# A change to a kernel

A Trainium2 kernel in Tile for eight cores. Each change is traced through the code before it is run; then its result is given, and at the end why.

## The inputs

From the reference program:

~~~python
D_MODEL = 1024
BATCH = 1
SEQ = 256
DEPTH = 2
N_MEM = 256
HEAD_DIM = 64
MIX_WIDTH = 3 * D_MODEL // 4
MIX_HEADS = MIX_WIDTH // HEAD_DIM
MEM_WIDTH = D_MODEL - MIX_WIDTH
MEM_HEADS = 4
MEM_HEAD_DIM = MEM_WIDTH // MEM_HEADS
DECAY_LORA = 64
AAA_LORA = 64
GATE_LORA = 128
LORA_TOTAL = DECAY_LORA + AAA_LORA + GATE_LORA
RWKV_COLS = 3 * MIX_WIDTH + LORA_TOTAL
CHUNK = 128
GMLP_GROUPS = MIX_HEADS
D_FF = 11 * D_MODEL // 4
N_EXPERTS = 8
TOP_K = 2
N_A = (DEPTH + 1) // 2
N_B = DEPTH // 2
RMS_EPS = 1e-6
GN_EPS = 64e-5
LN_EPS = 1e-5
kernel_name = "hybrid_rwkv7_gmlp_memxattn_moe"
_drawn_inputs = setup_float32
def setup_float32(seed: int = 0) -> dict:
    key = jax.random.key(0)
    ks = iter(jax.random.split(key, 40))
    nrm = lambda shape, scale: jax.random.normal(next(ks), shape, jnp.float32) * scale
    gain = lambda shape: 1.0 + nrm(shape, 0.02)
    d = D_MODEL
    return {
        "x": nrm((BATCH, SEQ, d), 1.0),
        "mem": nrm((BATCH, N_MEM, d), 1.0),
        "mem_norm_g": gain((d,)),
        "norm1_g": gain((DEPTH, d)),
        "w_kv_mem": nrm((DEPTH, d, 2 * MEM_WIDTH), d ** -0.5),
        "w_out": nrm((DEPTH, d, d), d ** -0.5),
        "norm2_g": gain((DEPTH, d)),
        "rwkv_w_in": nrm((N_A, d, RWKV_COLS + MEM_WIDTH), d ** -0.5),
        "rwkv_mu": jax.random.uniform(next(ks), (N_A, RWKV_COLS), jnp.float32, 0.0, 1.0),
        "rwkv_w0": jax.random.uniform(next(ks), (N_A, MIX_WIDTH), jnp.float32, -5.0, -0.5),
        "rwkv_w2": nrm((N_A, DECAY_LORA, MIX_WIDTH), 0.5 * DECAY_LORA ** -0.5),
        "rwkv_a0": nrm((N_A, MIX_WIDTH), 0.1),
        "rwkv_a2": nrm((N_A, AAA_LORA, MIX_WIDTH), AAA_LORA ** -0.5),
        "rwkv_g2": nrm((N_A, GATE_LORA, MIX_WIDTH), GATE_LORA ** -0.5),
        "rwkv_k_k": 0.85 + nrm((N_A, MIX_WIDTH), 0.05),
        "rwkv_k_a": 1.0 + nrm((N_A, MIX_WIDTH), 0.05),
        "rwkv_r_k": nrm((N_A, MIX_HEADS, HEAD_DIM), 0.1),
        "rwkv_lnx_w": gain((N_A, MIX_WIDTH)),
        "rwkv_lnx_b": nrm((N_A, MIX_WIDTH), 0.02),
        "ffn_w_gu": nrm((N_A, d, 2 * D_FF), d ** -0.5),
        "ffn_w_down": nrm((N_A, D_FF, d), D_FF ** -0.5),
        "gmlp_w_in": nrm((N_B, d, 2 * MIX_WIDTH + MEM_WIDTH), d ** -0.5),
        "gmlp_v_ln_g": gain((N_B, MIX_WIDTH)),
        "gmlp_v_ln_b": nrm((N_B, MIX_WIDTH), 0.02),
        "gmlp_w_s": nrm((N_B, GMLP_GROUPS, CHUNK, CHUNK), 0.5 * CHUNK ** -0.5),
        "gmlp_b_s": 1.0 + nrm((N_B, GMLP_GROUPS, CHUNK), 0.02),
        "moe_router": nrm((N_B, d, N_EXPERTS), d ** -0.5),
        "moe_w_gu": nrm((N_B, N_EXPERTS, d, 2 * D_FF), d ** -0.5),
        "moe_w_down": nrm((N_B, N_EXPERTS, D_FF, d), D_FF ** -0.5),
        "final_norm_g": gain((d,)),
    }
def setup_float32(seed=0):
    import zlib
    import numpy as np
    out = dict(_drawn_inputs(seed))
    spreads = {}
    factors = {'mem_norm_g': 3.955,
     'gmlp_v_ln_g': 78.681,
     'gmlp_v_ln_b': 64.0,
     'final_norm_g': 25.167,
     'rwkv_lnx_w': 9.791,
     'rwkv_lnx_b': 9.857,
     'gmlp_b_s': 24.333,
     'norm2_g': 4.217}
    for name, (base, spread) in spreads.items():
        noise = np.random.default_rng([zlib.crc32(name.encode()), seed]).standard_normal(out[name].shape)
        drawn = base * np.exp(spread * noise) if base else spread * noise
        out[name] = __import__('jax').numpy.asarray(drawn.astype(out[name].dtype))
    for name, factor in factors.items():
        out[name] = (out[name] * factor).astype(out[name].dtype)
    return out
def setup_inputs():
    return {k: jnp.asarray(v).astype(jnp.bfloat16) for k, v in setup_float32(0).items()}
~~~

## The kernel

This version passes the check below. Parts that the changes do not touch are left out, as marked.

~~~python
import math
import concourse.bass as bass
from concourse import mybir
from concourse.kernels.custom_comms import mesh
A = mybir.AluOpType
AF = mybir.ActivationFunctionType
BF = mybir.dt.bfloat16
F32 = mybir.dt.float32
FR = mybir.dt.float32r
FH = mybir.dt.float16
AX = mybir.AxisListType
RG = [list(range(8))]
ALL = ("core_a", "core_b", "hbm")
CW = math.exp(-0.5)
def input_shard_spec():
    return {
        "w_out": (None, None, ALL),
        "ffn_w_down": (None, None, ALL),
        "moe_w_gu": (None, ALL, None, None),
        "moe_w_down": (None, ALL, None, None),
    }
def kernel(tc, ins, outs):
# ... lines 23 to 29 left out
    th_v = pid_v % 2
    pid_a = act.partition_id()
    rp_a = pid_a % 6
    EN = mybir.EngineType
    DI = mybir.DependencyInfo(mybir.DependencyClass.Sync, mybir.DependencyReason.DATA)
    with tc.sbuf_pool(name="sb", bufs=1) as sb, tc.psum_pool(name="pp", bufs=5) as pp, tc.manual_schedule(
        engines={EN.Activation, EN.SP}
    ):
        cur = [sb]
        cmB = tc.sbuf_pool(name="sbB", bufs=1)
        B = cmB.__enter__()
        def S(shape, dt, name, tag=None, pool=None):
            return (pool or cur[0]).tile(shape, dt, name=name, tag=tag or name)
        def P(name, dt=F32, tag="ps"):
            n = 512 if dt in (F32, FR) else 1024
            if tag == "ps":
                return pp.tile([128, n], dt, name=name, tag="ps")
            return pp.tile([128, n], dt, name=name, tag=tag, bufs=2 if tag == "pm" else 1)
        def mm(out, lhsT, rhs, start=True, stop=True):
            return pe.matmul(out, lhsT=lhsT, rhs=rhs, start=start, stop=stop, skip_group_check=True)
        def after(inst, *others):
            for o in others:
                tc.add_manual_dep(inst.ins, o.ins.name, DI, reason="pace")
            return inst
# ... lines 54 to 56 left out
        def aff(out, in_, pattern, base, cm, op, fill=0.0):
            pool.affine_select(out=out, in_=in_, pattern=pattern, base=base, channel_multiplier=cm, compare_op=op, fill=fill)
# ... lines 59 to 65 left out
        wv = S([128, 8, 2, 128], BF, "wv", pool=B)
# ... lines 67 to 70 left out
        def warm(n, *insts, w=512):
            out = []
            for _ in range(n):
                i = mm(pw[:, 0:w], wrm[:, 0:128], wrm[:, 0:w])
                out.append(i)
                if insts:
                    after(i, *insts)
            return out
        rowsG = S([16, 128], BF, "rowsG")
        rowsA = S([6, 128], BF, "rowsA")
        rowsB = S([4, 128], BF, "rowsB")
        rowsC = S([38, 128], BF, "rowsC")
# ... lines 83 to 99 left out
        def winload(j):
            sp.dma_start(out=win[j][:], in_=wsrc[:, :, bass.ds(rp * 128 + 768 * j, 128)])
# ... lines 102 to 106 left out
        wq0 = S([128, 8, 64], BF, "wq0", pool=B)
# ... lines 108 to 142 left out
        wq1 = S([128, 8, 64], FH, "wq1")
# ... lines 144 to 149 left out
        def load_mgu(i):
            j, h = i // 2, i % 2
            sl = slice(2816 * h + 256 * j, 2816 * h + 256 * j + 256)
            t = mgu[h, j] = S([128, 8, 256], BF, "mgu%d_%d" % (h, j), tag="mg%d" % i, pool=sb)
            return sp.dma_start(out=t[:], in_=mgs[:, :, sl])
        def load_wdn():
            for r in range(8):
                sp.dma_start(out=wdn[:, r, 0:2, :], in_=dsrc[r, 0:256].rearrange("(j p) c -> p j c", p=128))
            sp.dma_start(out=wdn[0:96, :, 2, :], in_=dsrc[:, 256:352].rearrange("r p c -> p r c"))
        def load_l1():
            for j in (1, 0):
                sp.dma_start(out=gw[:, :, j, :].bitcast(BF), in_=gwsrc[:, :, bass.ds(rp * 128 + 768 * j, 128)])
            sp.dma_start(out=wq1[:].bitcast(BF), in_=gwsrc[:, :, bass.ds(hq * 64 + 1536, 64)])
            sp.dma_start(out=ws_sb[:], in_=ins["gmlp_w_s"][0].rearrange("g t s -> t g s")[:, bass.ds(rp * 2, 2), :])
            sp.dma_start(out=bs_sb[:], in_=ins["gmlp_b_s"][0, bass.ds(rp * 2, 2), :])
            sp.dma_start(out=rt_sb[:], in_=ins["moe_router"][0, bass.ds(pid * 128, 128), :])
            sp.dma_start(out=wo[:, 1], in_=wosrc[1])
# ... lines 167 to 169 left out
        def prefetch(n, *insts):
            for _ in range(n):
                if nmg[0] < lim[0]:
                    d = load_mgu(nmg[0])
                    nmg[0] += 1
                    if insts:
                        after(d, *insts)
# ... lines 177 to 188 left out
        maskB = S([128, 4, 128], BF, "maskB", pool=B)
        bdr = S([128, 128], FR, "bdr")
# ... lines 191 to 208 left out
        iop = S([128, 2], F32, "iop")
# ... lines 210 to 217 left out
        cols = {}
        def mkcol(nm, rows, n, tag, *deps):
            pr = P("pr" + nm, BF, tag=tag)
            after(pe.transpose(pr[:, 0:n], rows[:], ident[0:n, 0:n]), *deps)
            c = S([128, n], F32, "col" + nm, pool=sb)
            dve.tensor_copy(out=c[:], in_=pr[:, 0:n])
            return c
        colG = mkcol("G", rowsG, 16, "pm")
        colA = colB = colC = None
        def C(i):
            if i < 16:
                return colG[:, i : i + 1]
            if 48 <= i < 53:
                return colA[:, i - 48 : i - 47]
            if 53 <= i < 57:
                return colB[:, i - 53 : i - 52]
            if 57 <= i < 60:
                return colC[:, i - 22 : i - 21]
            if i < 48:
                return colC[:, i - 16 : i - 15]
            return colC[:, i - 28 : i - 27]
        c1 = S([128, 16], F32, "c1")
        D = lambda i: c1[:, i : i + 1]
# ... lines 241 to 243 left out
        nT = S([128, 8, 256], FH, "nT")
        sx = S([128, 2], F32, "sx")
        pm = S([128, 5, 256], F32, "pm")
        xjk = pm[:, 0:2, :].rearrange("p a t -> p (a t)").bitcast(BF)
        i_nt = []
        for a in range(2):
            act.activation(xjk, x_sb[:, a, :], AF.Square, accum_out=sx[:, a : a + 1])
        def xT(a, k0, kn, eng):
            px_ = P("pxt", BF)
            ts = slice(a * 128, a * 128 + 128)
            for k in range(kn):
                pe.transpose(px_[:, k * 128 : k * 128 + 128], x_sb[:, a, (k0 + k) * 128 : (k0 + k) * 128 + 128], ident[:])
            if eng is dve:
                i_nt.append(dve.tensor_mul(
                    out=nT[:, k0 : k0 + kn, ts], in0=px_[:, 0 : kn * 128].rearrange("p (k t) -> p k t", t=128),
                    in1=colG[:, k0 : k0 + kn].unsqueeze(2).to_broadcast([128, kn, 128])))
            else:
                for k in range(kn):
                    act.activation(nT[:, k0 + k, ts], px_[:, k * 128 : k * 128 + 128], AF.Copy, scale=colG[:, k0 + k : k0 + k + 1])
        onesr = S([128, 128], FR, "onesr", pool=sb)
        pjs, pps = {}, {}
        def proj_mm(i, kk=range(8)):
            if 0 in kk:
                pps[i] = P("proj")
            ps = pps[i]
            for k in kk:
                w = win[i][:, k, :] if i < 3 else win45[:, k, (i - 3) * 128 : (i - 2) * 128]
                last = mm(ps[:, 0:256], w, nT[:, k, :], k == 0, k == 7)
            return last
        def rsq_cols(src, nm):
            a_ = S([128, 2], F32, nm + "a")
            dve.tensor_scalar(out=a_[:], in0=src, scalar1=1.0 / 1024, scalar2=1e-6, op0=A.mult, op1=A.add)
            b_ = S([128, 2], F32, nm + "b")
            pool.tensor_tensor(out=b_[:], in0=a_[:], in1=mhalf[:], op=A.pow)
            return b_
        def bcast_cols(b_, nm, tag):
            dg = S([128, 2, 128], FR, nm + "dg", tag="n_dg")
            for a in range(2):
                dve.tensor_scalar(out=dg[:, a, :], in0=ident[:], scalar1=b_[:, a : a + 1], scalar2=None, op0=A.mult)
            if nm == "rsx":
                proj_mm(3, range(4))
            p_ = P(nm + "p", tag=tag)
            mm(p_[:, 0:256], onesr[:], dg[:].rearrange("p a t -> p (a t)"))
            if nm == "rsx":
                proj_mm(3, range(4, 8))
            o = S([128, 256], F32, nm + "o", pool=sb if nm == "rsm" else None)
            act.copy(out=o[:], in_=p_[:, 0:256])
            return o
        xT(0, 0, 8, dve)
        dve.tensor_copy(out=onesr[:], in_=onesb[:])
        xT(1, 0, 4, act)
        rsx_b = rsq_cols(sx[:], "rsx")
        xT(1, 4, 4, dve)
        warm(5)
        pmo = P("pmo", BF, tag="pm")
        for a in range(2):
            pe.transpose(pmo[:, a * 128 : a * 128 + 128], mo_sb[:, a, :], ident[:])
        sqo = S([128, 256], BF, "sqo")
        act.activation(sqo[:], pmo[:, 0:256], AF.Square)
        rsx = bcast_cols(rsx_b, "rsx", "ps")
        colA = mkcol("A", rowsA, 6, "pm")
        dve.tensor_scalar(out=c1[:, 0:5], in0=colA[:, 0:5], scalar1=-1.0, scalar2=1.0, op0=A.mult, op1=A.add)
        mto = S([128, 256], FH, "mto")
        act.activation(mto[:], pmo[:, 0:256], AF.Copy, scale=colA[:, 5:6])
# ... lines 308 to 310 left out
        stm = S([128, 2], F32, "stm")
        act.copy(out=stm[:], in_=psm[:, 0:2])
        memT = S([128, 8, 256], FH, "memT")
        stmg = S([128, 8, 2], F32, "stmg")
        def gather_part(dst, src, pattern="R p f -> S p R f"):
            mesh.tile_mesh_allgather_device(tc, dst, src, pattern, replica_groups=RG)
        with tc.collective(replica_groups=RG, shared_outs=[memT[:], stmg[:]], sems=2) as cc:
            i1 = cc.remote_dma_broadcast_einops(memT[:], mto[:], remote_sem=cc.sems[1], repeat="R p f -> S p R f")
            i2 = cc.remote_dma_broadcast_einops(stmg[:], stm[:], remote_sem=cc.sems[0], repeat="R p f -> S p R f")
            cc.wait_inc(cc.sems[1], i1, acquire=[memT[:]])
            cc.wait_inc(cc.sems[0], i2, acquire=[stmg[:]])
        r_, k_, v_, wa_, gd_ = [pm[:, i, :] for i in range(5)]
        wab = S([128, 256], FH, "wab")
        def proj_s(i):
            ps = pps[i]
            pjs[i] = B.tile([128, 256], F32, name="pjs", tag="pjs", bufs=2)
            dve.tensor_mul(out=pjs[i][:], in0=ps[:, 0:256], in1=rsx[:])
            if i in (1, 3):
                dve.tensor_scalar(out=pm[:, i, :], in0=pjs[i][:], scalar1=D(i), scalar2=None, op0=A.mult)
            else:
                act.activation(pm[:, i, :], pjs[i][:], AF.Copy, scale=D(i))
        def proj_l(i):
            return dve.scalar_tensor_tensor(out=pm[:, i, 1:256], in0=pjs[i][:, 0:255], scalar=C(48 + i), in1=pm[:, i, 1:256], op0=A.mult, op1=A.add)
        proj_s(3)
        proj_mm(1)
        colB = mkcol("B", rowsB, 4, "pm")
        proj_l(3)
        dve.tensor_scalar(out=c1[:, 5:9], in0=colB[:, 0:4], scalar1=0.5, scalar2=None, op0=A.mult)
        dve.tensor_copy(out=wab[64:128, :], in_=wa_[64:128, :])
        act.activation(wab[0:64, :], wa_[0:64, :], AF.Tanh)
        proj_s(1)
        dve.tensor_scalar(out=c1[:, 9:10], in0=c1[:, 8:9], scalar1=-1.0, scalar2=1.0, op0=A.mult, op1=A.add)
        proj_l(1)
        kkr = S([128, 256], F32, "kkr", tag="kkn")
        dve.tensor_scalar(out=kkr[:], in0=k_, scalar1=C(55), scalar2=None, op0=A.mult)
        sqk = S([128, 256], FR, "sqk")
        dve.tensor_mul(out=sqk[:], in0=kkr[:], in1=kkr[:])
        pz = P("pz")
        mm(pz[:, 0:256], wa2[:, 0:128], wab[:])
        mm(pz[:, 256:512], wa2[:, 128:256], wab[:])
        proj_mm(4)
        tw = S([128, 256], F32, "tw")
        act.activation(tw[:], pz[:, 0:256], AF.Tanh, scale=0.5, bias=D(5))
        ta = S([128, 256], F32, "ta")
        act.activation(ta[:], pz[:, 256:512], AF.Tanh, scale=0.5, bias=D(6))
        tw1 = tw
        dve.tensor_scalar(out=tw1[:], in0=tw[:], scalar1=1.0, scalar2=None, op0=A.add)
        t1 = S([128, 256], F32, "t1")
        pool.tensor_scalar(out=t1[:], in0=ta[:], scalar1=D(8), scalar2=D(9), op0=A.mult, op1=A.add)
        proj_s(4)
        cum = S([128, 256], F32, "cum")
        dve.tensor_tensor_scan(out=cum[:], data0=rst[:], data1=tw1[:], initial=0.0, op0=A.mult, op1=A.add)
        proj_l(4)
        tg = S([128, 256], F32, "tg")
        act.activation(tg[:], gd_, AF.Tanh, scale=0.5)
        act.preload_act_table_set("natural_log_exp_and_others")
        kp = S([128, 256], F32, "kp")
        pool.tensor_mul(out=kp[:], in0=t1[:], in1=k_)
        pk = P("pk")
        mm(pk[:, 0:256], bdr[:], sqk[:])
        rn = S([128, 256], F32, "rn")
        dve.tensor_scalar(out=rn[:], in0=pk[:, 0:256], scalar1=1e-24, scalar2=None, op0=A.max)
        cux = S([128, 256], F32, "cux", tag="gts")
        dve.tensor_sub(out=cux[:], in0=cum[:], in1=tw1[:])
        EW = S([128, 256], F32, "EW")
        EI = S([128, 256], F32, "EI")
        EX = S([128, 256], F32, "EX")
        act.activation(rn[:], rn[:], AF.Ln, scale=float(2**20))
        act.activation(rn[:], rn[:], AF.Exp, scale=-0.5, bias=l10[:])
        act.activation(EX[:], cux[:], AF.Exp, scale=-CW / 2)
        act.activation(EI[:], cum[:], AF.Exp, scale=CW / 2)
        proj_mm(0)
        i_pj = proj_mm(2)
        proj_s(0)
        act.activation(EW[:], cum[:], AF.Exp, scale=-CW / 2)
        ar = S([128, 2, 256], FR, "ar")
        al, rho = ar[:, 0, :], ar[:, 1, :]
        bn = S([128, 256], FR, "bn")
        ka = S([128, 256], FR, "ka")
        bt = S([128, 256], F32, "bt", tag="an")
        kkn = kkr
        dve.tensor_mul(out=kkn[:], in0=kkr[:], in1=rn[:])
        dve.tensor_mul(out=al, in0=kkn[:], in1=EX[:])
        dve.scalar_tensor_tensor(out=bt[:], in0=ta[:], scalar=1.0, in1=kkn[:], op0=A.add, op1=A.mult)
        dve.scalar_tensor_tensor(out=bn[:], in0=bt[:], scalar=-0.5, in1=EI[:], op0=A.mult, op1=A.mult)
        i_ka = dve.tensor_mul(out=ka[:], in0=kp[:], in1=EI[:])
        proj_l(0)
        proj_s(2)
        msum = S([128, 2], F32, "msum")
        dve.reduce_sum(out=msum[:], in_=stmg[:].rearrange("p r f -> p f r"), axis=AX.X)
        i_rho = pool.tensor_mul(out=rho, in0=r_, in1=EW[:])
        rsm_b = rsq_cols(msum[:], "rsm")
        prefetch(2, i_ka)
        UY = [S([128, 4, 128], FH, "UY%d" % h, tag="UY%d_0" % h) for h in range(2)]
        KR = [S([128, 4, 128], FH, "KR%d" % h) for h in range(2)]
        RK = [S([128, 2, 128], FH, "RK%d" % h) for h in range(2)]
        fl = "p i t -> p (i t)"
        pus, pkks, kps = [], [], {}
        def q_proj(l, src, wq, rsf=None):
            pq = P("pq", tag="pm")
            for k in range(8):
                mm(pq[0:64, 0:256], wq[:, k, :], src[:, k, :], k == 0, k == 7)
            qT = S([64, 128], FH, "qT%d" % l)
            sl = bass.ds(th_v * 128, 128)
            if rsf is None:
                dve.tensor_copy(out=qT[:], in_=pq[0:64, sl])
            else:
                dve.tensor_mul(out=qT[:], in0=pq[0:64, sl], in1=rsf[0:64, sl])
            return qT
        qT0 = q_proj(0, nT, wq0, rsx)
        kps["k"] = P("pkm", tag="pm")
        for h in range(2):
            for k in range(8):
                mm(kps["k"][0:64, h * 256 : h * 256 + 256], wk[:, k, h, :], memT[:, k, :], h == 0 and k == 0, k == 7)
        for h in range(2):
            hp = slice(64 * h, 64 * h + 64)
            pus.append(P("pu"))
            for a in range(2):
                ts = slice(a * 128, a * 128 + 128)
                mm(pus[h][:, a * 128 : a * 128 + 128], bn[hp, ts], al[hp, ts])
                mm(pus[h][:, 256 + a * 128 : 384 + a * 128], al[hp, ts], bn[hp, ts])
        for h in range(2):
            hp = slice(64 * h, 64 * h + 64)
            pkks.append(P("pkk"))
            for a in range(2):
                ts = slice(a * 128, a * 128 + 128)
                mm(pkks[h][:, a * 128 : a * 128 + 128], ka[hp, ts], al[hp, ts])
                mm(pkks[h][:, 256 + a * 128 : 384 + a * 128], bn[hp, ts], rho[hp, ts])
        XY = [[UY[h], S([128, 4, 128], FH, "UY%d_1" % h, tag=["win0", "win2"][h]), S([128, 4, 128], FH, "UY%d_2" % h, tag=["win1", "win45"][h])] for h in range(2)]
        def squaring(h, lev):
            nx = 1 + (lev % 2)
            xi = 0 if lev == 0 else 3 - nx
            X = XY[h][xi]
            if lev < 5:
                px = P("px")
                for a in range(2):
                    mm(px[:, a * 128 : a * 128 + 128], X[:, 2 + a, :], X[:, a, :])
                dve.tensor_copy(out=XY[h][nx][:, 0:2, :].rearrange(fl), in_=px[:, 0:256])
                if lev < 4:
                    py = P("py")
                    for a in range(2):
                        mm(py[:, a * 128 : a * 128 + 128], X[:, a, :], X[:, 2 + a, :])
                    act.copy(out=XY[h][nx][:, 2:4, :].rearrange(fl), in_=py[:, 0:256])
        dve.tensor_mul(out=UY[0][:].rearrange(fl), in0=pus[0][:], in1=maskA[:].rearrange(fl))
        dve.tensor_mul(out=UY[1][:].rearrange(fl), in0=pus[1][:], in1=maskA[:].rearrange(fl))
        squaring(0, 0)
        dve.tensor_mul(out=KR[0][:].rearrange(fl), in0=pkks[0][:], in1=maskB[:].rearrange(fl))
        squaring(1, 0)
        dve.tensor_mul(out=KR[1][:].rearrange(fl), in0=pkks[1][:], in1=maskB[:].rearrange(fl))
        proj_l(2)
        rsm = bcast_cols(rsm_b, "rsm", "ps")
        tkm = S([128, 2, 3, 128], FR, "tkm")
        MT = S([128, 3, 128], FR, "MT")
        NW = S([128, 3, 128], FR, "NW")
# ... lines 465 to 467 left out
        vt = S([128, 2, 128], FH, "vt")
        kT = [S([64, 256], FH, "kT%d" % l, pool=sb) for l in range(2)]
        vm = S([128, 2, 2, 128], FH, "vm", pool=sb)
        rkf = [S([128, 256], F32, "rkf%d" % h, tag=["sqk", "t1"][h]) for h in range(2)]
        pvm = P("pvm", tag="pm")
        for a in range(2):
            for k in range(8):
                mm(pvm[:, a * 256 : a * 256 + 256], memT[:, k, a * 128 : a * 128 + 128], wv[:, k], a == 0 and k == 0, k == 7)
        for l in range(2):
            dve.tensor_mul(out=kT[l][:], in0=kps["k"][0:64, l * 256 : l * 256 + 256], in1=rsm[0:64, :])
        for a in range(2):
            pt = P("ptk", tag="pm")
            ptv = pt[:, 0:384].rearrange("p (j c) -> p j c", j=3)
            ptvs.append(ptv)
            for j, t in enumerate((ka[:].bitcast(F32), v_, bn[:].bitcast(F32))):
                pe.transpose(ptv[:, j, :], t[:, a * 128 : a * 128 + 128], identf[:])
            act.copy(out=vt[:, a, :], in_=ptv[:, 1, :])
            act.copy(out=tkm[:, a], in_=ptv)
        act.copy(out=vm[:].rearrange("p a l f -> p (a l f)"), in_=pvm[:])
        prk = []
        for h in range(2):
            hp = slice(64 * h, 64 * h + 64)
            p_ = P("prk")
            prk.append(p_)
            for a in range(2):
                ts = slice(a * 128, a * 128 + 128)
                mm(p_[:, a * 128 : a * 128 + 128], ka[hp, ts], rho[hp, ts])
            act.copy(out=rkf[h][:], in_=p_[:, 0:256])
            pool.tensor_mul(out=RK[h][:].rearrange(fl), in0=rkf[h][:], in1=maskB[:, 2:4, :].rearrange(fl))
        pR = [pp.tile([128, 2, 2, 64], F32, name="pR%d" % h, tag="ps") for h in range(2)]
        RF = S([128, 2, 2, 2, 64], FR, "RF")
        Rh = [[S([128, 2, 2, 64], FH, "R%d_%d" % (h, i)) for i in range(2)] for h in range(2)]
        for h in range(2):
            hc = slice(64 * h, 64 * h + 64)
            for a in range(2):
                mm(pR[h][:, a, 0, :], al[:, a * 128 : a * 128 + 128], idenr[:, hc], a == 0, True)
            for a in range(2):
                mm(pR[h][:, a, 1, :], KR[h][:, a, :], vt[:, a, hc], False, True)
        def attention_(l, qT, sc, res):
            pss = P("pss", tag="pm")
            mm(pss[:, 0:256], qT[:], kT[l][:])
            yield
            mx = S([128, 2], F32, "mx%d" % l)
            dve.reduce_max(out=mx[:, 0:1], in_=pss[:, 0:256], axis=AX.X)
            if sc is None:
                dve.tensor_scalar(out=mx[:, 1:2], in0=mx[:, 0:1], scalar1=-0.125, scalar2=None, op0=A.mult)
            else:
                dve.tensor_scalar(out=mx[:, 1:2], in0=mx[:, 0:1], scalar1=sc, scalar2=-1.0, op0=A.mult, op1=A.mult)
            yield
            pe_ = S([128, 256], F32, "pe%d" % l, tag="g3" if l else "kkn")
            sm = S([128, 2], F32, "sm%d" % l)
            act.activation(pe_[:], pss[:, 0:256], AF.Exp, scale=0.125 if sc is None else sc, bias=mx[:, 1:2], accum_out=sm[:, 0:1])
            yield
            dve.reciprocal(out=sm[:, 1:2], in_=sm[:, 0:1])
            pn = S([128, 256], FH, "pn%d" % l)
            dve.scalar_tensor_tensor(out=pn[:], in0=pe_[:], scalar=sm[:, 1:2], in1=rsm[:], op0=A.mult, op1=A.mult)
            yield
            ptp = P("ptp", FH, tag="pm")
            for a in range(2):
                pe.transpose(ptp[:, a * 128 : a * 128 + 128], pn[:, a * 128 : a * 128 + 128], idenh[:])
            yield
            pT = S([128, 256], FH, "pT%d" % l)
            dve.tensor_copy(out=pT[:], in_=ptp[:, 0:256])
            yield
            po = P("po", tag="pm")
            for a in range(2):
                mm(po[:, 0:128], vm[:, a, l, :], pT[:, a * 128 : a * 128 + 128], a == 0, a == 1)
            yield
            ot = S([128, 128], FH, "ot%d" % l)
            act.activation(ot[:], po[:, 0:128], AF.Copy, scale=1.0 / 64)
            res.append(ot)
            yield
        def attention(*args):
            res = []
            for _ in attention_(*args, res):
                pass
            return res[0]
        res0 = []
        sg = S([128, 256], FH, "sg")
        bo = S([128, 256], FR, "bo", tag="an")
        gts = S([128, 256], F32, "gts")
        pbs = S([128, 256], F32, "pbs", tag="EI")
        G1 = S([128, 256], F32, "G1")
        G2 = S([128, 256], F32, "G2")
        att0 = None
        for lev in range(6):
            nx = 1 + (lev % 2)
            xi = 0 if lev == 0 else 3 - nx
            def update(h):
                R = Rh[h][lev % 2]
                for a in range(2):
                    i = mm(pR[h][:, a].rearrange("p i k -> p (i k)"), XY[h][xi][:, a, :], R[:, a].rearrange("p i k -> p (i k)"), False, True)
                if lev < 5:
                    if h == 0:
                        dve.tensor_copy(out=Rh[h][(lev + 1) % 2][:], in_=pR[h][:])
                    else:
                        act.copy(out=Rh[h][(lev + 1) % 2][:], in_=pR[h][:])
                return i
            if lev == 0:
                dve.tensor_copy(out=Rh[0][0][:], in_=pR[0][:])
                act.copy(out=Rh[1][0][:], in_=pR[1][:])
                update(0)
                i_lev = update(1)
                colC = mkcol("C", rowsC, 38, "pm")
                pool.tensor_scalar(out=sg[:], in0=tg[:], scalar1=0.5, scalar2=0.5, op0=A.mult, op1=A.add)
                pool.tensor_scalar(out=bo[:], in0=r_, scalar1=C(57), scalar2=None, op0=A.mult)
                pool.tensor_mul(out=bo[:], in0=bo[:], in1=kp[:])
                att0 = attention_(0, qT0, None, res0)
                next(att0)
            else:
                for h in range(2):
                    squaring(h, lev)
                    if lev < 5:
                        next(att0, None)
                    i_lev = update(h)
                if lev == 3:
                    pg = P("pg")
                    mm(pg[:, 0:256], g2[:], sg[:])
                    pb = P("pb", tag="pm")
                    mm(pb[:, 0:256], bdr[:], bo[:])
                elif lev == 4:
                    next(att0, None)
                    act.activation(gts[:], pg[:, 0:256], AF.Copy, scale=1.0 / 64)
                    ot0 = res0[0]
                    og0 = S([128, 8, 128], FH, "og0", pool=sb)
                    gather_part(og0[:], ot0[:])
                    pool.tensor_scalar(out=G1[:], in0=gts[:], scalar1=C(58), scalar2=None, op0=A.mult)
                elif lev == 5:
                    act.copy(out=pbs[:], in_=pb[:, 0:256])
                    pool.tensor_mul(out=G2[:], in0=pbs[:], in1=v_)
                    pool.tensor_scalar(out=G2[:], in0=G2[:], scalar1=C(59), scalar2=None, op0=A.add)
                    pool.tensor_mul(out=G2[:], in0=G2[:], in1=gts[:])
            prefetch(1, i_lev)
        cmF.__exit__(None, None, None)
        RH = S([128, 2, 2, 2, 64], FH, "RH")
        dve.tensor_copy(out=RF[:, :, :, 0, :], in_=pR[0][:])
        i_rf = act.copy(out=RF[:, :, :, 1, :], in_=pR[1][:])
        act.copy(out=RH[:, :, :, 0, :], in_=pR[0][:])
        dve.tensor_copy(out=RH[:, :, :, 1, :], in_=pR[1][:])
        Wc = lambda c: EW[:, 64 * c + 63 : 64 * c + 64]
        Zb = [None] * 4
        for c in range(3):
            a, cp = c // 2, slice(64 * (c % 2), 64 * (c % 2) + 64)
            pM = P("pM")
            mm(pM[:, 128:256], tkm[cp, a, 0, :], tkm[cp, a, 1, :], True, False)
# ... lines 613 to 653 left out
        act.copy(out=yb[:], in_=pY[:, 0:256])
# ... lines 655 to 694 left out
        def squares(xg, nm):
            sq = S([128, 8, 256], BF, nm + "_sq", tag="g3")
            for k in range(8):
                if k % 2 == 0:
                    act.activation(sq[:, k, :], xg[:, k, :], AF.Square)
                else:
                    dve.tensor_mul(out=sq[:, k, :], in0=xg[:, k, :], in1=xg[:, k, :])
            return sq
# ... lines 703 to 716 left out
        def mdn_alloc(i, kn, tg_):
            t = mdn[i] = S([128, kn, 1024], BF, "mdn%d" % i, tag=tg_)
            for q in range(0, kn, 2):
                mdq.append((t, 8 * i, q))
        def prefetch_d(n, *insts):
            for _ in range(n):
                if mdq:
                    t, k0, q = mdq.pop(0)
                    after(sp.dma_start(out=t[:, q : q + 2, :], in_=mds[:, k0 + q : k0 + q + 2, :]), *insts)
        def prefetch_any(n, *insts):
            for _ in range(n):
                if nmg[0] < 22:
                    prefetch(1, *insts)
                else:
                    prefetch_d(1, *insts)
        FT = [(0, 128), (128, 128), (256, 96)]
# ... lines 733 to 738 left out
        for j, (f0, fn) in enumerate(FT):
            pf = pp.tile([128, 2, 256], F32, name="pf", tag="ps")
# ... lines 741 to 756 left out
        for j, (f0, fn) in enumerate(FT):
            gu = gus[j]
            dve.tensor_mul(out=gu[0:fn], in0=fps[j][0:fn], in1=rs1[0:fn, :].unsqueeze(1).to_broadcast([fn, 2, 256]))
            sl = CP.tile([128, 256], F32, name="sl", tag="sm_", bufs=2)
# ... lines 761 to 787 left out
        xg2 = S([128, 8, 256], FH, "xg2", tag="g1")
# ... lines 789 to 799 left out
        pbs = P("pbs")
# ... lines 801 to 810 left out
        qT1 = None
# ... lines 812 to 835 left out
        rth = S([128, 1], F32, "rth")
        dve.tensor_scalar(out=rth[:], in0=rtk[:, bass.ds(th_v, 1)], scalar1=0.125, scalar2=None, op0=A.mult)
        stg = S([128, 8, 4], F32, "stg")
        gather_part(stg[:], st[:])
        dg2 = S([128, 2, 128], FR, "dg2", tag="g4")
        for a in range(2):
            after(dve.tensor_scalar(out=dg2[:, a, :], in0=ident[:], scalar1=rtk[:, a : a + 1], scalar2=None, op0=A.mult), i_vs)
        prb = P("prb")
        mm(prb[:, 0:256], onesr[:], dg2[:].rearrange("p a t -> p (a t)"))
        rsb = S([128, 256], F32, "rsb")
        dve.tensor_copy(out=rsb[:], in_=prb[:, 0:256])
        qT1 = q_proj(1, xg2, wq1)
        uu = S([128, 256], F32, "uu", tag="rs1")
        dve.tensor_mul(out=uu[:], in0=puu[:, 0:256], in1=rsb[:])
        ug = S([128, 256], F32, "ug")
        act.activation(ug[:], uu[:], AF.Gelu)
        act.preload_act_table_set("natural_log_exp_and_others")
        sts = S([128, 4], F32, "sts")
        i_st = dve.reduce_sum(out=sts[:], in_=stg[:, 0:6, :].rearrange("p r f -> p f r"), axis=AX.X)
        prefetch_any(2, i_st)
        mst = S([128, 8], F32, "mst")
        dve.tensor_scalar(out=mst[:, 0:4], in0=sts[:], scalar1=1.0 / 768, scalar2=None, op0=A.mult)
        dve.tensor_mul(out=mst[:, 4:6], in0=mst[:, 0:2], in1=mst[:, 0:2])
        dve.tensor_sub(out=mst[:, 6:8], in0=mst[:, 2:4], in1=mst[:, 4:6])
        dve.tensor_scalar(out=mst[:, 6:8], in0=mst[:, 6:8], scalar1=0.0, scalar2=None, op0=A.max)
        lr = S([128, 2], F32, "lr")
        act.activation(lr[:], mst[:, 6:8], AF.Ln, bias=epl[:])
# ... lines 863 to 882 left out
        x3, _, i_o1 = out_proj(1, mg1, og1, x2, None, "x3")
# ... lines 884 to 902 left out
        act.copy(out=x3t[:].rearrange("p a c -> p (a c)"), in_=px3[:, 0:256])
# ... lines 904 to 960 left out
        dve.reciprocal(out=gt[:], in_=de[:, 1, :])
# ... lines 962 to 978 left out
        ST = S([128, 256], BF, "ST")
# ... lines 980 to 985 left out
        dve.reduce_sum(out=gs[:], in_=pgs[:, 0:2], axis=AX.X)
# ... lines 987 to 1000 left out
        for j2 in range(11):
            pge = pp.tile([128, 2, 2, 128], F32, name="pge", tag="ps")
# ... lines 1003 to 1006 left out
            sm_ = CP.tile([128, 2, 128], F32, name="sm_", tag="sm_", bufs=2)
# ... lines 1008 to 1018 left out
        for q in range(2):
# ... lines 1020 to 1027 left out
            for c2 in range(2 * q, 2 * q + 2):
                pcm = pp.tile([128, 2, 8, 32], F32, name="pcm", tag="ps")
# ... lines 1030 to 1038 left out
        with tc.If(nsel > 128):
# ... lines 1040 to 1064 left out
            for j2 in range(11):
                pge = pp.tile([128, 2, 2, 128], F32, name="pge2", tag="ps")
# ... lines 1067 to 1070 left out
                sm_ = CP.tile([128, 2, 128], F32, name="sm2_", tag="sm_", bufs=2)
# ... lines 1072 to 1081 left out
            for c2 in range(4):
                pcm = pp.tile([128, 2, 8, 32], F32, name="pcm2", tag="ps")
# ... lines 1084 to 1091 left out
        ds = S([128, 256], F32, "ds", tag="ug")
# ... lines 1093 to 1119 left out
~~~

## The check

Each version is built for the chip and then run in the instruction-level simulator with its race detector on. The run must end, and the outputs must be finite and agree with the reference within bounds. A version can fail by a data race, a semaphore race, a deadlock, NaN or inf, wrong values, a read of memory that it has not written, or a refusal by the build. The simulator fills memory that was never written with NaN and refuses most reads of bytes that still belong to an earlier tile. Tile gives a tile its slot at its first write; tiles of one tag take their slots in the order in which the code first writes them, while other ready work may be reordered; a deadlock over slots is found when the kernel is built.

## Change 1, to the kernel above

~~~diff
--- before.py
+++ after.py
@@ -262,9 +262,9 @@
                     act.activation(nT[:, k0 + k, ts], px_[:, k * 128 : k * 128 + 128], AF.Copy, scale=colG[:, k0 + k : k0 + k + 1])
         onesr = S([128, 128], FR, "onesr", pool=sb)
         pjs, pps = {}, {}
-        def proj_mm(i, kk=range(8)):
+        def proj_mm(i, kk=range(8), tag="ps"):
             if 0 in kk:
-                pps[i] = P("proj")
+                pps[i] = P("proj", tag=tag)
             ps = pps[i]
             for k in kk:
                 w = win[i][:, k, :] if i < 3 else win45[:, k, (i - 3) * 128 : (i - 2) * 128]
@@ -289,6 +289,8 @@
             o = S([128, 256], F32, nm + "o", pool=sb if nm == "rsm" else None)
             act.copy(out=o[:], in_=p_[:, 0:256])
             return o
+        thw = S([128, 1], F32, "thw")
+        dve.tensor_copy(out=thw[:], in_=iop[:, bass.ds(th_v, 1)])
         xT(0, 0, 8, dve)
         dve.tensor_copy(out=onesr[:], in_=onesb[:])
         xT(1, 0, 4, act)
@@ -321,25 +323,21 @@
             cc.wait_inc(cc.sems[0], i2, acquire=[stmg[:]])
         r_, k_, v_, wa_, gd_ = [pm[:, i, :] for i in range(5)]
         wab = S([128, 256], FH, "wab")
-        def proj_s(i):
+        def proj_s(i, eng=None):
             ps = pps[i]
             pjs[i] = B.tile([128, 256], F32, name="pjs", tag="pjs", bufs=2)
             dve.tensor_mul(out=pjs[i][:], in0=ps[:, 0:256], in1=rsx[:])
-            if i in (1, 3):
-                dve.tensor_scalar(out=pm[:, i, :], in0=pjs[i][:], scalar1=D(i), scalar2=None, op0=A.mult)
-            else:
-                act.activation(pm[:, i, :], pjs[i][:], AF.Copy, scale=D(i))
+            (eng or dve).tensor_scalar(out=pm[:, i, :], in0=pjs[i][:], scalar1=D(i), scalar2=None, op0=A.mult)
         def proj_l(i):
             return dve.scalar_tensor_tensor(out=pm[:, i, 1:256], in0=pjs[i][:, 0:255], scalar=C(48 + i), in1=pm[:, i, 1:256], op0=A.mult, op1=A.add)
         proj_s(3)
+        proj_l(3)
+        colB = mkcol("B", rowsB, 4, "pm")
         proj_mm(1)
-        colB = mkcol("B", rowsB, 4, "pm")
-        proj_l(3)
-        dve.tensor_scalar(out=c1[:, 5:9], in0=colB[:, 0:4], scalar1=0.5, scalar2=None, op0=A.mult)
         dve.tensor_copy(out=wab[64:128, :], in_=wa_[64:128, :])
         act.activation(wab[0:64, :], wa_[0:64, :], AF.Tanh)
+        dve.tensor_scalar(out=c1[:, 5:9], in0=colB[:, 0:4], scalar1=0.5, scalar2=None, op0=A.mult)
         proj_s(1)
-        dve.tensor_scalar(out=c1[:, 9:10], in0=c1[:, 8:9], scalar1=-1.0, scalar2=1.0, op0=A.mult, op1=A.add)
         proj_l(1)
         kkr = S([128, 256], F32, "kkr", tag="kkn")
         dve.tensor_scalar(out=kkr[:], in0=k_, scalar1=C(55), scalar2=None, op0=A.mult)
@@ -348,30 +346,30 @@
         pz = P("pz")
         mm(pz[:, 0:256], wa2[:, 0:128], wab[:])
         mm(pz[:, 256:512], wa2[:, 128:256], wab[:])
-        proj_mm(4)
+        proj_mm(0)
         tw = S([128, 256], F32, "tw")
         act.activation(tw[:], pz[:, 0:256], AF.Tanh, scale=0.5, bias=D(5))
         ta = S([128, 256], F32, "ta")
         act.activation(ta[:], pz[:, 256:512], AF.Tanh, scale=0.5, bias=D(6))
+        act.preload_act_table_set("natural_log_exp_and_others")
+        pk = P("pk")
+        mm(pk[:, 0:256], bdr[:], sqk[:])
+        i_pj = proj_mm(2)
         tw1 = tw
         dve.tensor_scalar(out=tw1[:], in0=tw[:], scalar1=1.0, scalar2=None, op0=A.add)
         t1 = S([128, 256], F32, "t1")
+        pool.tensor_scalar(out=c1[:, 9:10], in0=c1[:, 8:9], scalar1=-1.0, scalar2=1.0, op0=A.mult, op1=A.add)
         pool.tensor_scalar(out=t1[:], in0=ta[:], scalar1=D(8), scalar2=D(9), op0=A.mult, op1=A.add)
-        proj_s(4)
+        kp = S([128, 256], F32, "kp")
+        pool.tensor_mul(out=kp[:], in0=t1[:], in1=k_)
+        proj_s(0, pool)
+        rn = S([128, 256], F32, "rn")
+        dve.tensor_scalar(out=rn[:], in0=pk[:, 0:256], scalar1=1e-24, scalar2=None, op0=A.max)
         cum = S([128, 256], F32, "cum")
         dve.tensor_tensor_scan(out=cum[:], data0=rst[:], data1=tw1[:], initial=0.0, op0=A.mult, op1=A.add)
-        proj_l(4)
-        tg = S([128, 256], F32, "tg")
-        act.activation(tg[:], gd_, AF.Tanh, scale=0.5)
-        act.preload_act_table_set("natural_log_exp_and_others")
-        kp = S([128, 256], F32, "kp")
-        pool.tensor_mul(out=kp[:], in0=t1[:], in1=k_)
-        pk = P("pk")
-        mm(pk[:, 0:256], bdr[:], sqk[:])
-        rn = S([128, 256], F32, "rn")
-        dve.tensor_scalar(out=rn[:], in0=pk[:, 0:256], scalar1=1e-24, scalar2=None, op0=A.max)
         cux = S([128, 256], F32, "cux", tag="gts")
         dve.tensor_sub(out=cux[:], in0=cum[:], in1=tw1[:])
+        proj_s(2, pool)
         EW = S([128, 256], F32, "EW")
         EI = S([128, 256], F32, "EI")
         EX = S([128, 256], F32, "EX")
@@ -379,9 +377,6 @@
         act.activation(rn[:], rn[:], AF.Exp, scale=-0.5, bias=l10[:])
         act.activation(EX[:], cux[:], AF.Exp, scale=-CW / 2)
         act.activation(EI[:], cum[:], AF.Exp, scale=CW / 2)
-        proj_mm(0)
-        i_pj = proj_mm(2)
-        proj_s(0)
         act.activation(EW[:], cum[:], AF.Exp, scale=-CW / 2)
         ar = S([128, 2, 256], FR, "ar")
         al, rho = ar[:, 0, :], ar[:, 1, :]
@@ -395,21 +390,23 @@
         dve.scalar_tensor_tensor(out=bn[:], in0=bt[:], scalar=-0.5, in1=EI[:], op0=A.mult, op1=A.mult)
         i_ka = dve.tensor_mul(out=ka[:], in0=kp[:], in1=EI[:])
         proj_l(0)
-        proj_s(2)
+        i_rho = pool.tensor_mul(out=rho, in0=r_, in1=EW[:])
         msum = S([128, 2], F32, "msum")
-        dve.reduce_sum(out=msum[:], in_=stmg[:].rearrange("p r f -> p f r"), axis=AX.X)
-        i_rho = pool.tensor_mul(out=rho, in0=r_, in1=EW[:])
-        rsm_b = rsq_cols(msum[:], "rsm")
         prefetch(2, i_ka)
+        proj_mm(4, range(8), "pm")
+        g4 = S([128, 256], F32, "g4")
+        act.copy(out=g4[:], in_=pps[4][:, 0:256])
         UY = [S([128, 4, 128], FH, "UY%d" % h, tag="UY%d_0" % h) for h in range(2)]
         KR = [S([128, 4, 128], FH, "KR%d" % h) for h in range(2)]
         RK = [S([128, 2, 128], FH, "RK%d" % h) for h in range(2)]
         fl = "p i t -> p (i t)"
         pus, pkks, kps = [], [], {}
-        def q_proj(l, src, wq, rsf=None):
+        def q_mm(src, wq):
             pq = P("pq", tag="pm")
             for k in range(8):
                 mm(pq[0:64, 0:256], wq[:, k, :], src[:, k, :], k == 0, k == 7)
+            return pq
+        def q_ev(l, pq, rsf=None):
             qT = S([64, 128], FH, "qT%d" % l)
             sl = bass.ds(th_v * 128, 128)
             if rsf is None:
@@ -417,25 +414,28 @@
             else:
                 dve.tensor_mul(out=qT[:], in0=pq[0:64, sl], in1=rsf[0:64, sl])
             return qT
-        qT0 = q_proj(0, nT, wq0, rsx)
+        pq0 = q_mm(nT, wq0)
+        qraw = S([64, 256], F32, "qraw")
+        act.copy(out=qraw[:], in_=pq0[0:64, 0:256])
+        for h in range(2):
+            hp = slice(64 * h, 64 * h + 64)
+            pus.append(P("pu"))
+            for a in range(2):
+                ts = slice(a * 128, a * 128 + 128)
+                mm(pus[h][:, a * 128 : a * 128 + 128], bn[hp, ts], al[hp, ts])
+                mm(pus[h][:, 256 + a * 128 : 384 + a * 128], al[hp, ts], bn[hp, ts])
         kps["k"] = P("pkm", tag="pm")
-        for h in range(2):
+        def k_mm(h):
             for k in range(8):
                 mm(kps["k"][0:64, h * 256 : h * 256 + 256], wk[:, k, h, :], memT[:, k, :], h == 0 and k == 0, k == 7)
         for h in range(2):
             hp = slice(64 * h, 64 * h + 64)
-            pus.append(P("pu"))
-            for a in range(2):
-                ts = slice(a * 128, a * 128 + 128)
-                mm(pus[h][:, a * 128 : a * 128 + 128], bn[hp, ts], al[hp, ts])
-                mm(pus[h][:, 256 + a * 128 : 384 + a * 128], al[hp, ts], bn[hp, ts])
-        for h in range(2):
-            hp = slice(64 * h, 64 * h + 64)
             pkks.append(P("pkk"))
             for a in range(2):
                 ts = slice(a * 128, a * 128 + 128)
                 mm(pkks[h][:, a * 128 : a * 128 + 128], ka[hp, ts], al[hp, ts])
                 mm(pkks[h][:, 256 + a * 128 : 384 + a * 128], bn[hp, ts], rho[hp, ts])
+        k_mm(0)
         XY = [[UY[h], S([128, 4, 128], FH, "UY%d_1" % h, tag=["win0", "win2"][h]), S([128, 4, 128], FH, "UY%d_2" % h, tag=["win1", "win45"][h])] for h in range(2)]
         def squaring(h, lev):
             nx = 1 + (lev % 2)
@@ -452,13 +452,10 @@
                         mm(py[:, a * 128 : a * 128 + 128], X[:, a, :], X[:, 2 + a, :])
                     act.copy(out=XY[h][nx][:, 2:4, :].rearrange(fl), in_=py[:, 0:256])
         dve.tensor_mul(out=UY[0][:].rearrange(fl), in0=pus[0][:], in1=maskA[:].rearrange(fl))
+        proj_l(2)
         dve.tensor_mul(out=UY[1][:].rearrange(fl), in0=pus[1][:], in1=maskA[:].rearrange(fl))
-        squaring(0, 0)
         dve.tensor_mul(out=KR[0][:].rearrange(fl), in0=pkks[0][:], in1=maskB[:].rearrange(fl))
-        squaring(1, 0)
         dve.tensor_mul(out=KR[1][:].rearrange(fl), in0=pkks[1][:], in1=maskB[:].rearrange(fl))
-        proj_l(2)
-        rsm = bcast_cols(rsm_b, "rsm", "ps")
         tkm = S([128, 2, 3, 128], FR, "tkm")
         MT = S([128, 3, 128], FR, "MT")
         NW = S([128, 3, 128], FR, "NW")
@@ -469,31 +466,16 @@
         kT = [S([64, 256], FH, "kT%d" % l, pool=sb) for l in range(2)]
         vm = S([128, 2, 2, 128], FH, "vm", pool=sb)
         rkf = [S([128, 256], F32, "rkf%d" % h, tag=["sqk", "t1"][h]) for h in range(2)]
-        pvm = P("pvm", tag="pm")
-        for a in range(2):
-            for k in range(8):
-                mm(pvm[:, a * 256 : a * 256 + 256], memT[:, k, a * 128 : a * 128 + 128], wv[:, k], a == 0 and k == 0, k == 7)
-        for l in range(2):
-            dve.tensor_mul(out=kT[l][:], in0=kps["k"][0:64, l * 256 : l * 256 + 256], in1=rsm[0:64, :])
-        for a in range(2):
-            pt = P("ptk", tag="pm")
+        for a in range(2):
+            pt = P("ptk")
             ptv = pt[:, 0:384].rearrange("p (j c) -> p j c", j=3)
             ptvs.append(ptv)
             for j, t in enumerate((ka[:].bitcast(F32), v_, bn[:].bitcast(F32))):
                 pe.transpose(ptv[:, j, :], t[:, a * 128 : a * 128 + 128], identf[:])
             act.copy(out=vt[:, a, :], in_=ptv[:, 1, :])
             act.copy(out=tkm[:, a], in_=ptv)
-        act.copy(out=vm[:].rearrange("p a l f -> p (a l f)"), in_=pvm[:])
-        prk = []
-        for h in range(2):
-            hp = slice(64 * h, 64 * h + 64)
-            p_ = P("prk")
-            prk.append(p_)
-            for a in range(2):
-                ts = slice(a * 128, a * 128 + 128)
-                mm(p_[:, a * 128 : a * 128 + 128], ka[hp, ts], rho[hp, ts])
-            act.copy(out=rkf[h][:], in_=p_[:, 0:256])
-            pool.tensor_mul(out=RK[h][:].rearrange(fl), in0=rkf[h][:], in1=maskB[:, 2:4, :].rearrange(fl))
+        squaring(0, 0)
+        squaring(1, 0)
         pR = [pp.tile([128, 2, 2, 64], F32, name="pR%d" % h, tag="ps") for h in range(2)]
         RF = S([128, 2, 2, 2, 64], FR, "RF")
         Rh = [[S([128, 2, 2, 64], FH, "R%d_%d" % (h, i)) for i in range(2)] for h in range(2)]
@@ -503,6 +485,24 @@
                 mm(pR[h][:, a, 0, :], al[:, a * 128 : a * 128 + 128], idenr[:, hc], a == 0, True)
             for a in range(2):
                 mm(pR[h][:, a, 1, :], KR[h][:, a, :], vt[:, a, hc], False, True)
+        def rk_gram():
+            for h in range(2):
+                hp = slice(64 * h, 64 * h + 64)
+                p_ = P("prk", tag="pm")
+                for a in range(2):
+                    ts = slice(a * 128, a * 128 + 128)
+                    mm(p_[:, a * 128 : a * 128 + 128], ka[hp, ts], rho[hp, ts])
+                act.copy(out=rkf[h][:], in_=p_[:, 0:256])
+                pool.tensor_mul(out=RK[h][:].rearrange(fl), in0=rkf[h][:], in1=maskB[:, 2:4, :].rearrange(fl))
+        pvms = []
+        def v_mm(a):
+            if a == 0:
+                pvms.append(P("pvm", tag="pm"))
+            pvm = pvms[0]
+            for k in range(8):
+                mm(pvm[:, a * 256 : a * 256 + 256], memT[:, k, a * 128 : a * 128 + 128], wv[:, k], a == 0 and k == 0, k == 7)
+            if a == 1:
+                act.copy(out=vm[:].rearrange("p a l f -> p (a l f)"), in_=pvm[:])
         def attention_(l, qT, sc, res):
             pss = P("pss", tag="pm")
             mm(pss[:, 0:256], qT[:], kT[l][:])
@@ -520,7 +520,7 @@
             yield
             dve.reciprocal(out=sm[:, 1:2], in_=sm[:, 0:1])
             pn = S([128, 256], FH, "pn%d" % l)
-            dve.scalar_tensor_tensor(out=pn[:], in0=pe_[:], scalar=sm[:, 1:2], in1=rsm[:], op0=A.mult, op1=A.mult)
+            dve.scalar_tensor_tensor(out=pn[:], in0=pe_[:], scalar=sm[:, 1:2], in1=rsmt[0][:], op0=A.mult, op1=A.mult)
             yield
             ptp = P("ptp", FH, tag="pm")
             for a in range(2):
@@ -542,7 +542,7 @@
             for _ in attention_(*args, res):
                 pass
             return res[0]
-        res0 = []
+        res0, rsmt = [], []
         sg = S([128, 256], FH, "sg")
         bo = S([128, 256], FR, "bo", tag="an")
         gts = S([128, 256], F32, "gts")
@@ -566,37 +566,55 @@
             if lev == 0:
                 dve.tensor_copy(out=Rh[0][0][:], in_=pR[0][:])
                 act.copy(out=Rh[1][0][:], in_=pR[1][:])
+                dve.reduce_sum(out=msum[:], in_=stmg[:].rearrange("p r f -> p f r"), axis=AX.X)
+                rsm_b = rsq_cols(msum[:], "rsm")
                 update(0)
                 i_lev = update(1)
-                colC = mkcol("C", rowsC, 38, "pm")
-                pool.tensor_scalar(out=sg[:], in0=tg[:], scalar1=0.5, scalar2=0.5, op0=A.mult, op1=A.add)
-                pool.tensor_scalar(out=bo[:], in0=r_, scalar1=C(57), scalar2=None, op0=A.mult)
-                pool.tensor_mul(out=bo[:], in0=bo[:], in1=kp[:])
-                att0 = attention_(0, qT0, None, res0)
-                next(att0)
+                k_mm(1)
+                colC = mkcol("C", rowsC, 38, "ps")
+                pool.tensor_mul(out=g4[:], in0=g4[:], in1=rsx[:])
+                pool.tensor_scalar(out=gd_, in0=g4[:], scalar1=D(4), scalar2=None, op0=A.mult)
+                qT0 = q_ev(0, qraw, rsx)
             else:
                 for h in range(2):
                     squaring(h, lev)
-                    if lev < 5:
+                    if lev >= 2:
                         next(att0, None)
                     i_lev = update(h)
-                if lev == 3:
+                if lev == 1:
+                    rsmt.append(bcast_cols(rsm_b, "rsm", "ps"))
+                    for l in range(2):
+                        dve.tensor_mul(out=kT[l][:], in0=kps["k"][0:64, l * 256 : l * 256 + 256], in1=rsmt[0][0:64, :])
+                    v_mm(0)
+                    v_mm(1)
+                    pjs[4] = g4
+                    proj_l(4)
+                    act.activation(g4[:], gd_, AF.Exp, scale=-1.0)
+                    pool.tensor_scalar(out=g4[:], in0=g4[:], scalar1=1e30, scalar2=1.0, op0=A.min, op1=A.add)
+                    pool.tensor_scalar(out=bo[:], in0=r_, scalar1=C(57), scalar2=None, op0=A.mult)
+                    pool.tensor_mul(out=bo[:], in0=bo[:], in1=kp[:])
+                    att0 = attention_(0, qT0, None, res0)
+                elif lev == 2:
+                    dve.reciprocal(out=sg[:], in_=g4[:])
+                    rk_gram()
+                elif lev == 3:
                     pg = P("pg")
                     mm(pg[:, 0:256], g2[:], sg[:])
                     pb = P("pb", tag="pm")
                     mm(pb[:, 0:256], bdr[:], bo[:])
                 elif lev == 4:
-                    next(att0, None)
                     act.activation(gts[:], pg[:, 0:256], AF.Copy, scale=1.0 / 64)
+                    act.copy(out=pbs[:], in_=pb[:, 0:256])
+                    pool.tensor_scalar(out=G1[:], in0=gts[:], scalar1=C(58), scalar2=None, op0=A.mult)
+                    pool.tensor_mul(out=G2[:], in0=pbs[:], in1=v_)
+                    pool.tensor_scalar(out=G2[:], in0=G2[:], scalar1=C(59), scalar2=None, op0=A.add)
+                    pool.tensor_mul(out=G2[:], in0=G2[:], in1=gts[:])
+                elif lev == 5:
+                    for _ in att0:
+                        pass
                     ot0 = res0[0]
                     og0 = S([128, 8, 128], FH, "og0", pool=sb)
                     gather_part(og0[:], ot0[:])
-                    pool.tensor_scalar(out=G1[:], in0=gts[:], scalar1=C(58), scalar2=None, op0=A.mult)
-                elif lev == 5:
-                    act.copy(out=pbs[:], in_=pb[:, 0:256])
-                    pool.tensor_mul(out=G2[:], in0=pbs[:], in1=v_)
-                    pool.tensor_scalar(out=G2[:], in0=G2[:], scalar1=C(59), scalar2=None, op0=A.add)
-                    pool.tensor_mul(out=G2[:], in0=G2[:], in1=gts[:])
             prefetch(1, i_lev)
         cmF.__exit__(None, None, None)
         RH = S([128, 2, 2, 2, 64], FH, "RH")
@@ -844,7 +862,7 @@
         mm(prb[:, 0:256], onesr[:], dg2[:].rearrange("p a t -> p (a t)"))
         rsb = S([128, 256], F32, "rsb")
         dve.tensor_copy(out=rsb[:], in_=prb[:, 0:256])
-        qT1 = q_proj(1, xg2, wq1)
+        qT1 = q_ev(1, q_mm(xg2, wq1))
         uu = S([128, 256], F32, "uu", tag="rs1")
         dve.tensor_mul(out=uu[:], in0=puu[:, 0:256], in1=rsb[:])
         ug = S([128, 256], F32, "ug")
~~~

### Trace

1. Diff in order:
- `proj_mm` gains `tag`.
- `thw` [128,1] copies a column of `iop`.
- `proj_s` scales on DVE or Pool instead of ACT.
- colB and `c1[:, 5:9]` reorder; the column-9 write moves to Pool.
- `proj_mm(0)` and `proj_mm(2)` come earlier; the natural-log table preload comes earlier; `tg` goes.
- `proj_mm(4)` goes to a "pm" bank and is copied to SBUF `g4`.
- `q_proj` splits into `q_mm`/`q_ev`, with `qraw` between.
- The K projection is split into `k_mm(0)` and `k_mm(1)`.
- ptk goes from "pm" to "ps"; `rk_gram` and `v_mm` move into the level loop; colC goes from "pm" to "ps".
- `rsm` becomes `rsmt[0]`; attention starts at level 2.
- The gate becomes 1/(1+exp(-g)); the gather of `og0` moves to level 5.
- `qT1` uses the two new functions.

2. `thw`: `iop` is [128,2], and `bass.ds(th_v, 1)` with `th_v = pid_v % 2` stays in bounds. The writers of `iop` lie in omitted lines. Nothing printed reads `thw`, so it carries no value onward.

3. `proj_s(0, pool)` and `proj_s(2, pool)`: could Pool touch PSUM, which the Trainium skill forbids? The PSUM read is `dve.tensor_mul(out=pjs[i][:], in0=ps[:, 0:256], ...)`. Pool then reads SBUF `pjs` and `c1` and writes SBUF `pm`. The other new Pool inputs (`g4`, `rsx`, `pbs`, `bo`, `gts`) are SBUF too. Legal.

4. Tag "pjs", two slots, first writes 3, 1, 0, 2. Tile 0 takes the slot of 3 after `proj_l(3)`; tile 2 takes the slot of 1 after `proj_l(1)`. Both come earlier in the code. `proj_l(0)` and `proj_l(2)` release the last two. Projection 4 allocates none, because `pjs[4] = g4`. No cycle.

5. `c1` columns: `c1[:, 5:9]` is written before tw and ta use D(5), D(6). Pool writes column 9 from column 8, then reads D(8), D(9) for `t1`. Writer before reader in each case, with Tile tracking them.

6. "ps", five slots. The projection stretch has proj1, pz, proj0, pk, proj2, each drained by printed DVE or ACT reads. Next: pu0, pu1, pkk0, pkk1, ptk0 fill five. ptk1 needs a release: `UY[0]`'s multiply frees pu0, and ptk0 is freed by two ACT copies. ptk needs `v_`, finished by `proj_l(2)`, which sits after the `UY[0]` multiply and depends on no later ps tile. px, py, px, py follow, then pR0, pR1.

7. Levels with two pR slots held leave three. Level 0: colC takes one, freed by its DVE copy. Level 1: px, py per head, then the rsm broadcast, freed by its ACT copy. Level 3: pg stays until level 4's `act.activation(gts...)`; level 4 meanwhile needs px for each head, one bank at a time or two. Three suffice; level 5 makes none.

8. "pm", two slots: proj4, pq, pkm, then pvm, pss, prk0, prk1, pb, ptp, po. proj4 is released by the `g4` copy and pq by the `qraw` copy, both on ACT before anything later. pkm is held until the kT multiplies at level 1; pvm is written after them in the code, and the vm copy frees it.

9. Question: at level 2 pss is live (its Exp comes at level 3) while both prk are written. Could prk1 demand the slot of pss? The slots come from a free pool; prk0's ACT copy is before prk1's matmuls and frees the other slot. A strict rotation would have blocked the kernel above as well: its ptk1 would have wanted pvm's slot, whose ACT copy comes after ptk1's copies in manually ordered ACT. Since that version passes, rotation is ruled out and prk1 gets prk0's slot.

10. Attention steps: level 2 gives pss and mx; level 3 Exp and pn; level 4 ptp and pT; level 5 po and `ot`. At level 3 pss is gone before pb. At level 4 ptp takes the slot beside pb; pb is freed by the pbs copy. `for _ in att0` then exhausts the generator, so `res0[0]` exists. At level 1 the `lev >= 2` guard keeps `next` off a None.

11. Accumulation in pkm: `k_mm(0)` sets start at h=0, k=0; `k_mm(1)` has no start. By the Trainium skill's PSUM page, first_mm clears bits over the whole bank, so columns 256:512 overwrite first and then add. The bank stays pkm's, so no other start intervenes. pvm works alike with its two halves adjacent. Code order puts the starting matmul first.

12. Gate: ACT copies projection 4 into g4; Pool multiplies by rsx and writes `gd_`, all 256 columns; `proj_l(4)` adds `g4[:, 0:255]` times C(52). Only after that does ACT overwrite g4 with Exp of `-gd_`; Tile orders that write after the read. Pool forms min(.,1e30)+1 and the reciprocal yields sigmoid, equal to the old 0.5*tanh(g/2)+0.5. With unit-scale projections Exp is far from overflow. `sg` is written at level 2, read by pg at level 3.

13. Activation tables: the only Tanh calls left in this stretch are wab, tw and ta, all before the moved preload. After it come Ln, Exp and Copy, which fit the set; by the Trainium skill copy is in every set.

14. Reused SBUF tags: rkf in "sqk" and "t1" after pk and kp are done; pe0 in "kkn" after bt; bo in "an" after bn; pbs in "EI" after ka; the UY tiles in win0, win1, win2, win45 after projections 0 to 4. The new `g4` by default has tag "g4", the tag of `dg2`. If the pool is the same, g4's last read (the reciprocal) precedes dg2's write. Other users of that tag are omitted.

15. Pool lifetime: wv and maskB are in pool B and are now read at levels 1 and 2. Could B close first? The kernel above read wv after lines 465 to 467, and everything from there to the end of the loop is printed with no closing of B; only `cmF` closes, after the loop. So B is open.

16. Names: colC is set at level 0, before C(57) at level 1; `rsm_b` at level 0, used at level 1; `qT0` at level 0, used at level 1. `qraw[0:64, sl]` and `rsx[0:64, sl]` both start at partition 0. `q_ev(1, q_mm(xg2, wq1))` is the old q_proj body. Growth is g4 and qraw against tg, about 1 KiB; the total cannot be formed.

17. Gather of og0 moves from level 4 to level 5 but stays after `ot0` and before the printed later gathers, on all cores alike. No order between collectives changes in the printed lines.

18. The riskiest access is prk1 beside live pss in two "pm" banks, closed by `act.copy(out=rkf[h][:], in_=p_[:, 0:256])`, which frees prk0. No fault is found; the remaining doubt is SBUF space and the "g4" tag in omitted lines. The forecast is that it passes.

Verdict before the run: it passes the check (chance of passing: 77 in 100).

### Result

The version was refused by the build.

~~~text
ValueError: Not accumulating in float32! This might be a precision bug. Fix or silence `with nc.allow_low_precision(reason=...):`
~~~

## Trying a fix

The message refuses an operation of the accumulating or precision-guarded kind whose output is not float32; it names no line, so the site is found by comparison. The version before the change built. Its printed reductions write float32 (`msum`, `sts`), and so does the attention's `dve.reciprocal(out=sm[:, 1:2], ...)`. The change adds one guarded call with a narrow output: `dve.reciprocal(out=sg[:], in_=g4[:])`. Here `g4` is F32, but `sg = S([128, 256], FH, "sg")` is float16. Before, `sg` came from a plain Pool `tensor_scalar`, where the narrowing was allowed. A repair can take the reciprocal in float32 and narrow it separately. `g4` has no later reader, so it can hold the result without new space, and `sg` stays float16 for `mm(pg[:, 0:256], g2[:], sg[:])`. No other printed reciprocal or reduction has a narrow output.

~~~diff
--- before.py
+++ after.py
@@ -596,5 +596,6 @@
                     att0 = attention_(0, qT0, None, res0)
                 elif lev == 2:
-                    dve.reciprocal(out=sg[:], in_=g4[:])
+                    dve.reciprocal(out=g4[:], in_=g4[:])
+                    dve.tensor_copy(out=sg[:], in_=g4[:])
                     rk_gram()
                 elif lev == 3:
~~~

The reciprocal now writes F32, and `tensor_copy` only converts, as printed copies into float16 tiles already do. Input and output of the reciprocal are the same bytes, element by element, and Tile orders the copy after it and `pg` after the copy. No tile or bank is added. The values differ from the intended ones at most by float16 rounding. What remains is what the refusal hid: SBUF space, slots under the reordered tags and the moved projections. Chance of passing: 77 in 100.

The patched version passed the check.

It was not run on a chip. The patch cures the fault for the check: the division is kept in float32, and a separate copy narrows it. It gives up no part of the change and adds one VectorE instruction. The gate still reaches `mm(pg[:, 0:256], g2[:], sg[:])` as float16, so the patch moves the narrowing out of the guarded call and does not make that operand more precise. "No other printed reciprocal or reduction has a narrow output" says too much: `dve.reciprocal(out=gt[:], in_=de[:, 1, :])` and the sum into `gs` have their output tiles declared in left-out lines.

## Why change 1 failed

The rule that decides the case is the builder's: the builder refuses a float16 output of a VectorE reciprocal, although a reciprocal sums nothing, unless the call is silenced as the message says, with `nc.allow_low_precision`. It comes from the message and from the passing run, in which the division and its neighbours differ only in the output tile and the added copy.

Before the change a Pool `tensor_scalar` wrote the gate tile, and the builder accepted float16 from it.

On a chip. The build refuses this version, so no program exists and nothing reaches a chip.

The trace in hindsight. The forecast in step 18 is false, and step 12 left the gap behind it; what step 12 says of the arithmetic and the order holds. It noted when `sg` is written and read, but never put the output dtype beside the call that now writes it.

The check's description counts a refusal by the build as a failure, and no step asked whether the builder accepts the changed VectorE call with a 16-bit output. Step 3 checked the new Pool operands only, and step 18 limited the remaining doubt to space and the "g4" tag.

The slot and ordering steps meet no contradiction: the patched version passed with those lines unchanged.

To carry over. When a change moves the write of a float16 tile to a different instruction, compare the output dtype with the builder's float32 check for that call; `dve.reciprocal` into float16 is refused here even though it sums nothing. Take the reciprocal in float32 and narrow it with a copy, or, where the narrow result is meant, use the `nc.allow_low_precision` that the message offers.
